# A change to a kernel

A Trainium2 kernel in Tile. Each change is traced through the code before it is run; then its result is given, and at the end why.

## The inputs

From the reference program:

~~~python
D_MODEL = 1024
BATCH = 1
SEQ = 1024
DEPTH = 1
CTX_LEN = 256
GRID_W = 64
D_CONV = 1024
CONV_W = 3
N_HEADS = 8
DK = 64
DV = 128
D_MLSTM = N_HEADS * DV
D_FF = 4 * D_MODEL
CHUNK = 128
N_DIR = 2
N_BRANCH = 2
EPS = 1e-6
STATE_SPLITS = (N_HEADS * DK, D_MLSTM, N_DIR * N_HEADS, N_DIR * N_HEADS)
REST_SPLITS = (N_HEADS * DK, D_MLSTM, D_CONV, D_CONV, D_CONV, N_BRANCH * D_MODEL)
COL_SPLITS = STATE_SPLITS + REST_SPLITS
D_IN = sum(COL_SPLITS)
N_STATE_COLS = sum(STATE_SPLITS)
COL_OFFSETS = tuple(np.cumsum(COL_SPLITS)[:-1].tolist())
STATE_OFFSETS = tuple(np.cumsum(STATE_SPLITS)[:-1].tolist())
F_GATE_OFFSET = N_HEADS * DK + D_MLSTM + N_DIR * N_HEADS
kernel_name = "hybrid_conv_mlstm_prefix_dit"
_drawn_inputs = setup_inputs
def setup_inputs(seed: int = 0) -> dict:
    key = jax.random.key(seed)
    ks = jax.random.split(key, 20)
    def nrm(k, shape, s):
        return jax.random.normal(k, shape, jnp.float32) * s
    b_in = nrm(ks[7], (DEPTH, D_IN), 0.02)
    b_in = b_in.at[:, F_GATE_OFFSET:F_GATE_OFFSET + N_DIR * N_HEADS].add(
        jnp.tile(jnp.linspace(3.0, 6.0, N_HEADS), N_DIR))
    return {
        "x": nrm(ks[0], (BATCH, SEQ, D_MODEL), 1.0),
        "c": nrm(ks[1], (BATCH, D_MODEL), 1.0),
        "ctx": nrm(ks[2], (BATCH, CTX_LEN, D_MODEL), 1.0),
        "c_ctx": nrm(ks[3], (D_MODEL,), 1.0),
        "w_mod": nrm(ks[4], (DEPTH, D_MODEL, 6 * D_MODEL), 0.5 * D_MODEL ** -0.5),
        "b_mod": nrm(ks[5], (DEPTH, 6 * D_MODEL), 0.02),
        "norm1_w": 1.0 + nrm(ks[6], (DEPTH, D_MODEL), 0.02),
        "w_in": nrm(ks[8], (DEPTH, D_MODEL, D_IN), D_MODEL ** -0.5),
        "b_in": b_in,
        "conv_w": nrm(ks[9], (DEPTH, CONV_W, D_CONV), 0.5),
        "mlstm_norm_w": 1.0 + nrm(ks[10], (DEPTH, D_MLSTM), 0.02),
        "w_conv_out": nrm(ks[11], (DEPTH, D_CONV, D_MODEL), D_CONV ** -0.5),
        "w_mlstm_out": nrm(ks[12], (DEPTH, D_MLSTM, D_MODEL), D_MLSTM ** -0.5),
        "w_out": nrm(ks[13], (DEPTH, D_MODEL, D_MODEL), D_MODEL ** -0.5),
        "norm2_w": 1.0 + nrm(ks[14], (DEPTH, D_MODEL), 0.02),
        "w_ff1": nrm(ks[15], (DEPTH, D_MODEL, D_FF), D_MODEL ** -0.5),
        "w_ff2": nrm(ks[16], (DEPTH, D_FF, D_MODEL), D_FF ** -0.5),
        "final_norm_w": 1.0 + nrm(ks[17], (D_MODEL,), 0.02),
    }
def setup_inputs(seed=0):
    import zlib
    import numpy as np
    out = dict(_drawn_inputs(seed))
    spreads = {}
    factors = {'ctx': 24.792,
     'c_ctx': 27.344,
     'norm1_w': 6.798,
     'mlstm_norm_w': 64.0,
     'norm2_w': 48.784,
     'final_norm_w': 8.045,
     'w_mlstm_out': 3.082}
    for name, (base, spread) in spreads.items():
        noise = np.random.default_rng([zlib.crc32(name.encode()), seed]).standard_normal(out[name].shape)
        drawn = base * np.exp(spread * noise) if base else spread * noise
        out[name] = __import__('jax').numpy.asarray(drawn.astype(out[name].dtype))
    for name, factor in factors.items():
        out[name] = (out[name] * factor).astype(out[name].dtype)
    return out
~~~

## The kernel

This version passes the check below. Parts that the changes do not touch are left out, as marked.

~~~python
from contextlib import ExitStack
import concourse.bass as bass
import concourse.tile as tile
from concourse import mybir
from concourse._compat import with_exitstack
F32 = mybir.dt.float32
F32R = mybir.dt.float32r
AF = mybir.ActivationFunctionType
ALU = mybir.AluOpType
PSUM = bass.MemoryType.PSUM
P = 128
D = 1024
KT = 8
T = 1024
TT = 8
NCTX = 2
H = 8
NF = 32
EPS = 1e-6
NPG = 37
NPG2 = 4
PUMP = 1300.0
F32N = (1, 2, 3, 4, 5, 8)
LO_G = (1, 4, 5, 6, 9, 11, 12, 15)
ORDER = (
# ... lines 26 to 32 left out
MOD_RATE = 0.16
YC = 448
U_K, U_Q, U_O, U_X, U_GC, U_GB, U_MA, U_MB = 0, 4, 8, 16, 24, 32, 40, 48
NUNIT = 56
COLS = {}
# ... lines 38 to 41 left out
NCOL = _off
CST = {}
# ... lines 44 to 49 left out
NCST = _off
@with_exitstack
def tile_block(ctx: ExitStack, tc: tile.TileContext, x, cx, w_mod1, w_mod, w_v0, w_v, w_unit, w_conv, w_mls, w_o, w_f1, w_f2, cols_d, rows_d, cst_d, out):
# ... lines 53 to 55 left out
        def __init__(self, e):
            self.e = e
        def __getattr__(self, name):
            f = getattr(self.e, name)
            def call(*a, **kw):
                i = f(*a, **kw)
                if pinned[0]:
                    tc.keep_in_program_order(i)
                return i
            return call
    V, A, G, PE, SY = Engine(nc.vector), Engine(nc.scalar), Engine(nc.gpsimd), Engine(nc.tensor), nc.sync
    cpool = ctx.enter_context(tc.tile_pool(name="cpool", bufs=1))
    dpool = ctx.enter_context(tc.tile_pool(name="dpool", bufs=1, space=bass.MemoryType.DRAM))
    pg = ctx.enter_context(tc.tile_pool(name="pg", bufs=NPG))
    ws = ctx.enter_context(tc.tile_pool(name="ws", bufs=2))
    def store(dst, src):
        nc.gpsimd.dma_start(dst, src)
    def dma(dst, src, pin=True):
        i = SY.dma_start(dst, src)
        if pin:
            tc.keep_in_program_order(i)
    uid = [0]
    def nm(s):
        uid[0] += 1
        return f"{s}_{uid[0]}"
    def page(shape, dt=F32, name="pg"):
        return pg.tile(shape, dt, tag="pg", name=nm(name))
    def half(name):
        return ws.tile([P, 512], F32, tag="half", name=nm(name), bufs=4)
    cols = cpool.tile([P, NCOL], F32, name="cols")
    cst0 = cpool.tile([P, NCST0], F32, name="cst0")
    cst1 = page([P, NCST - NCST0], name="cst1")
    def col(name, i=0, n=1):
        o = COLS[name][0] + i
        return cols[:, o : o + n]
    def C(name):
        o, n = CST[name]
        if o < NCST0:
            return cst0[:, o : o + n]
        return cst1[:, o - NCST0 : o - NCST0 + n]
    ident, flip = C("ident"), C("flip")
    mask = C("mask").rearrange("p (d t) -> p d t", d=2)
    def split(src, hi, lo, eng_hi=None, eng_lo=None, pin=False):
        p, pinned[0] = pinned[0], pinned[0] or pin
        V.tensor_copy(hi, src) if eng_hi is V else A.activation(hi, src, AF.Copy)
        (eng_lo or G).tensor_tensor(lo, src, hi.bitcast(F32), op=ALU.subtract)
        pinned[0] = p
    def load_w_now(src, eng_lo=None, eng_hi=None):
        n = 1024
        st = ws.tile([P, n], F32, tag="wst", name=nm("wst"))
        dma(st, src, pin=False)
        hi = ws.tile([P, n], F32R, tag="whi", name=nm("whi"))
        lo = ws.tile([P, n], F32R, tag="wlo", name=nm("wlo"))
        split(st, hi, lo, eng_hi, eng_lo)
        return hi, lo
    stream, ready = [], []
    def fetch(n=1):
        while stream and len(ready) < n:
            ready.append(load_w_now(*stream.pop(0)))
    def take():
        fetch(1)
        w = ready.pop(0)
        fetch(1)
        return w
    pumps = []
    credit = [0.0]
    def pump_one():
        while pumps:
            try:
                next(pumps[0])
                return
            except StopIteration:
                pumps.pop(0)
    def pump(ns):
        credit[0] += ns
        while credit[0] >= PUMP:
            credit[0] -= PUMP
            pump_one()
    def keep(f):
        def call(*a, **kw):
            p, pinned[0] = pinned[0], True
            f(*a, **kw)
            pinned[0] = p
        return call
    def drain():
        while pumps:
            pump_one()
    dma(cols, cols_d)
    ps_es = ExitStack()
    wm = ps_es.enter_context(tc.tile_pool(name="wm", bufs=2))
    psg = ctx.enter_context(tc.tile_pool(name="psg", bufs=3, space=PSUM))
    psm = ps_es.enter_context(tc.tile_pool(name="psm", bufs=1, space=PSUM))
    psg2, turn = [], [0]
    def bank(tag="g"):
        if tag == "g":
            pool = psg
            if psg2:
                pool = (psg, psg2[0])[turn[0] % 8 > 2]
                turn[0] += 1
            return pool.tile([P, 512], F32, tag="g", name=nm("psg"))
        return psm.tile([P, 512], F32, tag=tag, name=nm("ps" + tag), bufs=2 if tag == "o" else 1)
    sig = cpool.tile([P, 16], F32, name="sig")
    A.activation(sig, col("c2", 0, 16), AF.Sigmoid)
    sil = cpool.tile([P, 8, 2], F32, name="sil")
    V.tensor_tensor(sil, col("c2", 0, 16).rearrange("p (v k) -> p k v", v=2), sig.rearrange("p (v k) -> p k v", v=2), op=ALU.mult)
    silr = cpool.tile([P, 8, 4], F32R, name="silr")
    V.tensor_copy(silr[:, :, 0:2], sil)
    V.tensor_tensor(silr[:, :, 2:4], sil, silr[:, :, 0:2].bitcast(F32), op=ALU.subtract)
    sil4 = cpool.tile([P, 8, 4], F32, name="sil4")
    V.memset(sil4, 0.0)
    V.tensor_copy(sil4[:, :, 0:2], sil)
    eps_c = cpool.tile([P, 1], F32, name="eps_c")
# ... lines 168 to 170 left out
    def wide(st, eng_hi=None, eng_lo=None):
        hi, lo = page([P, 1024], F32R, "whi"), page([P, 1024], F32R, "wlo")
        split(st, hi, lo, eng_hi, eng_lo, pin=True)
        return hi, lo
    def load_wide(src, **kw):
        st = page([P, 1024], name="wst")
        dma(st, src)
        return wide(st, **kw)
    def load_wide_s(src, **kw):
        st = ws.tile([P, 1024], F32, tag="wst", name=nm("wst"))
        dma(st, src)
        return wide(st, **kw)
    dma(cst0, cst_d[:, :NCST0])
    def rstd_of(xt, scratch):
        ss = ws.tile([P, 1], F32, tag="ss", name=nm("ss"))
        keep(A.activation)(scratch, xt, AF.Square, accum_out=ss)
        sd = ws.tile([P, 1], F32, tag="sd", name=nm("sd"))
        A.activation(sd, ss, AF.Sqrt, bias=eps_c, scale=1.0 / D)
        rs = ws.tile([P, 1], F32, tag="rs", name=nm("rs"))
        V.reciprocal(rs, sd)
        return rs
    def transposed(tiles, k):
        b = bank(("m0", "o", "m1", "o")[k % 4])
        for j, t in enumerate(tiles):
            PE.transpose(b[:, j * P : (j + 1) * P], xs[t][:, k * P : (k + 1) * P], ident)
        return b[:, : len(tiles) * P]
    comb = ws.tile([4, 2], F32, tag="comb", name="comb", bufs=1)
# ... lines 198 to 200 left out
    mod1 = cpool.tile([P, 2, 2, 8], F32, name="mod1")
    bmod1 = col("bmod", 0, 16).rearrange("p (s k) -> p s k", s=2)
    def mod_load(n):
        w = page([P, 1024], name="wmod")
        dma(w, w_mod1[n // 2, n % 2])
        if n in F32N:
            return [(sil4, w)]
        hi, lo = [page([P, 1024], F32R, t_) if n % 2 else ws.tile([P, 1024], F32R, tag=t_, name=nm(t_)) for t_ in ("whi", "wlo")]
        A.activation(hi, w, AF.Copy)
        lows["o", n] = lambda: (G if n in LO_G else V).tensor_tensor(lo, w, hi.bitcast(F32), op=ALU.subtract)
        return [(silr, hi), (silr, lo)]
    def mod_rows(k):
        b = bank("o")[0:4, 0:256]
        for n in (2 * k, 2 * k + 1):
            ops = loads.pop(n)
            for j in range(4):
                for i, (a, w_) in enumerate(ops):
                    PE.matmul(b, a[:, 4 * (n % 2) + j, :], w_[:, j * 256 : j * 256 + 256], start=n % 2 == 0 and j == 0 and i == 0, stop=n % 2 == 1 and j == 3 and i == len(ops) - 1)
        return b
    def mod_cols(k, r):
        for s_ in range(2):
            PE.matmul(mcol[:, 4 * k + 2 * s_ : 4 * k + 2 * s_ + 2], r[:, s_ * P : (s_ + 1) * P], comb, start=True, stop=True)
        V.tensor_tensor(mod1[:, :, :, k], mcol[:, 4 * k : 4 * k + 4].rearrange("p (s v) -> p v s", s=2), bmod1[:, :, k][:, None, :].to_broadcast([P, 2, 2]), op=ALU.add)
        V.tensor_scalar(mod1[:, :, 1, k], mod1[:, :, 1, k], 1.0, col("n1", k), op0=ALU.add, op1=ALU.mult)
    hh_ = [page([P, T], F32R, "hh") for _ in range(KT)]
    hl_ = [page([P, T], F32R, "hl") for _ in range(KT)]
    def modulate(src, hi, sh, sc, i, keep=None):
        tmp = keep if keep is not None else half("mtmp")[:, : src.free_size()]
        if i % 2 and keep is None:
            A.activation(tmp, src, AF.Identity, bias=sh, scale=sc)
        else:
            V.tensor_scalar(tmp, src, sc, sh, op0=ALU.mult, op1=ALU.add)
        if hi is not None:
            A.activation(hi, tmp, AF.Copy)
        return tmp
    def modulate_split(src, hi, lo, sh, sc, i, keep=None):
        tmp = modulate(src, hi, sh, sc, i, keep)
        if hi is not None:
            (G if i % 2 else V).tensor_tensor(lo, tmp, hi.bitcast(F32), op=ALU.subtract)
    def cs_(k):
        return slice((k % 4) * 256, (k % 4) * 256 + 256)
    PASS = ((0, 0), (0, 1), (1, 0))
    def gemm_unit(w, act, rate=1.0):
        o = [bank(), bank()]
        for hf in range(2):
            for k in range(KT):
                for i, (a, b) in enumerate(PASS):
                    PE.matmul(o[hf], w[a][:, k * P : (k + 1) * P], act[b][k][:, hf * 512 : hf * 512 + 512], start=k == 0 and i == 0, stop=k == KT - 1 and i == 2)
                pump(650 * rate)
        return o
    hT = (hh_, hl_)
    def gemm_k(w, act, hf, o, k):
        for i, (a, b) in enumerate(PASS):
            for w_, o_ in zip(w, o):
                PE.matmul(o_, w_[a][:, k * P : (k + 1) * P], act[b][k][:, hf * 512 : hf * 512 + 512], start=k == 0 and i == 0, stop=k == KT - 1 and i == 2)
    def gemm_half(w, act, hf, o):
        for k in range(KT):
            gemm_k(w, act, hf, o, k)
    kb8 = cpool.tile([P, 4], F32, name="kb8")
    V.tensor_scalar(kb8, col("unit_b", U_K, 4), 0.125, None, op0=ALU.mult)
    def evac_k(p, kT, o, hf):
        A.activation(kT[:, hf * 512 : hf * 512 + 512], o, AF.Identity, bias=kb8[:, p : p + 1], scale=0.125)
    def evac_q(p, q2, o, hf):
        for hh in range(2):
            for dd in range(2):
                A.activation(
                    q2[hf][dd * 64 : dd * 64 + 64, hh, :], o[hh * 64 : hh * 64 + 64, :],
                    AF.Identity, bias=col("unit_b", U_Q + p)[hh * 64 : hh * 64 + 64, :],
                )
# ... lines 270 to 280 left out
    gb = wm.tile([P, 32], F32, name="gb", bufs=1)
    dma(gb, rows_d[0:1, 1024:1056].to_broadcast([P, 32]))
    gz = wm.tile([P, 2, 160], F32, tag="e", name="gz", bufs=3)
    def v_out(p):
        vb = wm.tile([P, 256], F32, tag="vb", name=nm("vb"), bufs=1)
        dma(vb, rows_d[0:1, p * 256 : p * 256 + 256].to_broadcast([P, 256]), pin=p == 0)
        va = [page([P, 2, 4, 129], name="va") for _ in range(2)]
        vc = wm.tile([P, 2, 2, 129], F32, tag="vc", name=nm("vc"), bufs=1)
        for t_ in (*va, vc):
            G.memset(t_[:, :, :, 128:129], 1.0)
        return va, vc, vb
    def load_v0(i):
        kn = min(3, KT - 3 * i)
        st = ws.tile([P, 1024], F32, tag="wst", name=nm("v0s"))[:, :864].rearrange("p (k n) -> p k n", n=288)
        dma(st[:, :kn, :], w_v0[:, 3 * i : 3 * i + kn, :])
        hi, lo = [ws.tile([P, 3, 288], F32R, tag=t_, name=nm(t_)) if i < 2 else page([P, 3, 288], F32R, t_) for t_ in ("whi", "wlo")]
        A.activation(hi[:, :kn, :], st[:, :kn, :], AF.Copy)
        lows["b", i] = lambda: V.tensor_tensor(lo[:, :kn, :], st[:, :kn, :], hi[:, :kn, :].bitcast(F32), op=ALU.subtract)
        return [(hi[:, k, :], lo[:, k, :]) for k in range(kn)]
    def begin_v(p):
        wts = []
        fetch(2)
        for _ in range(2):
            hi, lo = [w.rearrange("p (k n) -> p k n", n=256) for w in ready.pop(0)]
            wts += [(hi[:, k, :], lo[:, k, :]) for k in range(4)]
            fetch(1)
        return *v_out(p), wts, 256
    def chunk_v(p, c, vs):
        _, _, _, wts, n = vs
        o = bank()
        for k in range(KT):
# ... lines 312 to 316 left out
            for i, (a, b) in enumerate(((0, 0), (0, 1), (1, 0))):
                PE.matmul(o[:, :n], acts[a], wts[k][b], start=k == 0 and i == 0, stop=k == KT - 1 and i == 2)
            if k % 4 == 3:
                pump(1300)
        return o
    def chunk_out(p, c, vs, o):
        va, vc, vb, _, _ = vs
        dst = va[c // 4][:, :, c % 4, 0:128] if c < 8 else vc[:, :, c - 8, 0:128]
        V.tensor_tensor(dst, o[:, 0:256].rearrange("p (h v) -> p h v", h=2), vb.rearrange("p (h v) -> p h v", h=2), op=ALU.add)
        if p == 0:
            for i in range(2):
                gd_ = (gz[:, i, 0:128].rearrange("p (d c h) -> p d c h", d=2, c=8)[:, :, c] if c < 8 else gz[:, i, 128:160].rearrange("p (d c h) -> p d c h", d=2, c=2)[:, :, c - 8])
                s_ = slice(i * 16, i * 16 + 16)
                V.tensor_tensor(gd_, o[:, 256 + i * 16 : 272 + i * 16].rearrange("p (d h) -> p d h", d=2), gb[:, s_].rearrange("p (d h) -> p d h", d=2), op=ALU.add)
    def proj_v(p):
        vs = begin_v(p)
        for c in (8, 9, 0, 1, 2, 3, 4, 5, 6, 7):
            chunk_out(p, c, vs, chunk_v(p, c, vs))
            if c == 5:
                fetch(1)
        return vs[:2]
    def proj_k(p):
# ... lines 339 to 346 left out
        for k in range(KT):
            for i, (a, b) in enumerate(PASS):
                PE.matmul(o[:, :256], w[a][:, k * P : (k + 1) * P], (hch, hcl)[b][k // 4][:, cs_(k)], start=k == 0 and i == 0, stop=k == KT - 1 and i == 2)
        pump(2600)
        A.activation(kcT, o[:, :256], AF.Identity, bias=kb8[:, p : p + 1], scale=0.125)
        return kT, kcT
    def proj_q(p):
        q2 = [page([P, 2, 512], name="q2") for _ in range(2)]
        o = gemm_unit(take(), hT)
        for hf in range(2):
            evac_q(p, q2, o[hf], hf)
        return q2
    gt = {n_: cpool.tile([P, 160 if n_ == "a" else 128], F32, name="gt_" + n_) for n_ in ("a", "wk", "gd")}
    ga = gt["a"]
    gv = {n_: t_[:, 0:128].rearrange("p (d c h) -> p d c h", d=2, c=8) for n_, t_ in gt.items()}
    wkc = cpool.tile([P, 2, 2, 8], F32, name="wkc")
    md = cpool.tile([P, 8, 8], F32, name="md")
    hsT = [None] * H
    nmd = dpool.tile([2, P, P], F32, name="nmd")
    nmv = nmd.rearrange("i (d c h) t -> i d c h t", d=2, c=8)
    def gates():
        IF = cst1[:, 0:256]
# ... lines 369 to 372 left out
        def small(n):
            i = next(i for i in range(3) if used[i] + n <= 1024)
            used[i] += n
            return sm[i][:, used[i] - n : used[i]]
# ... lines 377 to 417 left out
        at = small(128)
# ... lines 419 to 474 left out
    wqz = [wm.tile([P, 2, 2, 128], F32, name=f"wqz{i}", bufs=1) for i in range(2)]
    for t_ in wqz:
        G.memset(t_, 0.0)
    def mlstm(p, va, vc, kT, kcT, q2):
        h0 = 2 * p
        cs = [page([P, 2, 4, 129], name="cs") for _ in range(2)]
        def C_(t, c):
            return t[c // 4][:, :, c % 4, :]
        def weighted_k(src, wk):
            kt_ = bank("u")
            PE.transpose(kt_[:, 0:128], src, ident)
            kw = wm.tile([P, 2, 2, 64], F32, tag="kw", name=nm("kw"))
            V.tensor_tensor(
                kw, kt_[:, 0:128].rearrange("p (h k) -> p h k", h=2)[:, :, None, :].to_broadcast([P, 2, 2, 64]),
                wk.rearrange("p d h -> p h d")[:, :, :, None].to_broadcast([P, 2, 2, 64]), op=ALU.mult)
            return kw.rearrange("p h d k -> p h (d k)")
# ... lines 491 to 509 left out
        def prep(c):
            e = wm.tile([P, 2, 2, 128], F32, tag="e", name=nm("e"), bufs=3)
            dma(e, nmv[0, :, c, h0 : h0 + 2, :].unsqueeze(0).to_broadcast([P, 2, 2, 128]), pin=False)
            w = wm.tile([P, 2, 128], F32, tag="w", name=nm("w"))
# ... lines 514 to 524 left out
        def scores(c, e):
            sd = []
            for hh in range(2):
                lo_ = slice(hh * 64, hh * 64 + 64)
                mt = bank(("m0", "m1")[hh])
                PE.matmul(mt[:, 0:128], kT[lo_, c * P : (c + 1) * P], q2[c // 4][lo_, hh, (c % 4) * P : (c % 4) * P + P], start=True, stop=True)
                sdt = wm.tile([P, 2, 128], F32, tag="sdt", name=nm("sdt"), bufs=3)
                keep(V.tensor_tensor)(sdt, mt[:, None, 0:128].to_broadcast([P, 2, 128]), e[:, :, hh], op=ALU.mult)
                sd.append(sdt)
            return sd
# ... lines 535 to 545 left out
        ssq = wm.tile([P, 2, 8], F32, tag="ssq", name=nm("ssq"), bufs=2)
        for c in range(8):
# ... lines 548 to 561 left out
            for hh in range(2):
                o2 = ots[hh][:, 0:258].rearrange("p (d v) -> p d v", d=2)
                dn = wm.tile([P, 2], F32, tag="dn", name=nm("dn"))
                V.tensor_tensor(dn, o2[:, :, 128], gv["gd"][:, :, c, h0 + hh], op=ALU.max)
                V.scalar_tensor_tensor(dn, o2[:, :, 128], -1.0, dn, op0=ALU.mult, op1=ALU.max)
                rcp = wm.tile([P, 2], F32, tag="rcp", name=nm("rcp"))
# ... lines 568 to 571 left out
                sq = wm.tile([P, 128], F32, tag="sq", name=nm("sq"), bufs=1)
# ... lines 573 to 594 left out
    TILES = (range(4), range(4, 8), range(8, 10))
    def feat(g, k):
        v, sl = (0, slice(g * 512, g * 512 + 512)) if g < 2 else (1, cs_(k))
        hi, lo = (hh_[k], hl_[k]) if g < 2 else (hch[k // 4], hcl[k // 4])
        return hi[:, sl], lo[:, sl], mod1[:, v, 0, k : k + 1], mod1[:, v, 1, k : k + 1]
    def load(t):
        xs[t] = page([P, D], name="x")
        dma(xs[t], x[t * P : (t + 1) * P, :] if t < 8 else cx[(t - 8) * P : (t - 7) * P, :])
    def square(t):
        xh = page([P, D], name="xh")
        ss = ws.tile([P, 1], F32, tag="ss", name=nm("ss"))
        A.activation(xh, xs[t], AF.Square, accum_out=ss)
        sd = ws.tile([P, 1], F32, tag="sd", name=nm("sd"))
        A.activation(sd, ss, AF.Sqrt, bias=eps_c, scale=1.0 / D)
        made["h", t] = xh, sd
    def hat(t):
        xh, sd = made.pop(("h", t))
        rs = ws.tile([P, 1], F32, tag="rs", name=nm("rs"))
        V.reciprocal(rs, sd)
        V.tensor_scalar(xh, xs[t], rs, None, op0=ALU.mult)
        xs[t] = xh
    def item(i):
# ... lines 617 to 647 left out
        elif op == "w":
            st = ws.tile([P, 1024], F32, tag="wst", name=nm("wst"))
# ... lines 650 to 681 left out
    def evac2(o, f):
        for hf in range(2):
            f(o[hf], slice(hf * 512, hf * 512 + 512))
# ... lines 685 to 690 left out
        def f(b, s):
            sg = half("sg")
            A.activation(sg, b, AF.Sigmoid, bias=col("unit_b", U_O + h))
            V.tensor_tensor(sg, sg, hsT[h][:, s], op=ALU.mult)
            split(sg, hi[:, s], lo[:, s], eng_lo=V)
# ... lines 696 to 701 left out
    B = (Bh, Bl)
    ps_es.close()
    psg2.append(ctx.enter_context(tc.tile_pool(name="psg2", bufs=5, space=PSUM)))
    pg2 = ctx.enter_context(tc.tile_pool(name="pg2", bufs=NPG2))
    def page2(shape, dt=F32, name="pg2"):
        return pg2.tile(shape, dt, tag="pg2", name=nm(name))
    def gated(mu, act, n, f, rate=0.0):
        om = gemm_unit(take(), hT, rate)
        sg = [half("sg") for _ in range(2)]
        for hf in range(2):
            A.activation(sg[hf], om[hf], AF.Sigmoid, bias=col("unit_b", mu + n))
        oy = gemm_unit(take(), act, rate)
        for hf in range(2):
            f(oy[hf], sg[hf], slice(hf * 512, hf * 512 + 512))
    m2 = cpool.tile([P, 4, 8], F32, name="m2")
    ones_r = pg2.tile([P, P], F32R, tag="ones", name="ones_r", bufs=1)
    V.tensor_copy(ones_r, C("ones"))
    def mod_rest():
        for s in range(4):
            acc = page([P, D], name="macc")
            for k in range(KT):
                st = pg2.tile([P, D], F32, tag="mst", name=nm("mst"), bufs=1)
# ... lines 724 to 743 left out
    def grow(s, bs=None):
        g = page([P, D], name="grow")
        for hf in range(2):
            b = bs[hf] if bs else bank()
            for k in range(4):
                PE.transpose(b[:, k * P : (k + 1) * P], m2[:, s, 4 * hf + k : 4 * hf + k + 1].to_broadcast([P, P]), ident)
            A.copy(g[:, hf * 512 : hf * 512 + 512], b)
        return g
# ... lines 752 to 758 left out
    def split_a():
        hi, lo = page([P, T], F32R, "Ah"), page([P, T], F32R, "Al")
        split(Af.pop(0), hi, lo)
        Ah.append(hi)
        Al.append(lo)
# ... lines 764 to 784 left out
        def f(b, sg, s):
            V.tensor_tensor(sg, b, sg, op=ALU.mult)
            G.tensor_tensor(t2[n][:, s], t2[n][:, s], sg, op=ALU.add)
        gated(U_MA, (Ah, Al), n, f)
    Mp = {}
    for hf in range(2):
        for n in range(KT):
            if n % 2 == 0:
                Mp[hf, n // 2] = page([P, 2, 512], F32R, "Mh"), page([P, 2, 512], F32R, "Ml")
            hi, lo = Mp[hf, n // 2]
            split(t2[n][:, hf * 512 : hf * 512 + 512], hi[:, n % 2], lo[:, n % 2], eng_lo=V if n % 2 else G)
    g1 = grow(0)
    x1 = [None] * TT
    x1s = dpool.tile([TT, P, D], F32, name="x1s")
    f0 = [page([P, 2, 512], name="f0") for _ in range(4)]
    f1 = []
    ops = {}
    def feat2(fs, k):
        return fs[k // 2][:, k % 2, :]
    def part(i, k):
        return ops[i, k]
    def operand(i, src, later=False, **kw):
        todo = []
        for k in range(0, 4, 2):
            hi, lo = page([P, 2, 512], F32R, "oh"), page([P, 2, 512], F32R, "ol")
            for j in range(2):
                ops[i, k + j] = hi[:, j, :], lo[:, j, :]
                todo.append(lambda k=k, j=j: split(src(k + j), *part(i, k + j), eng_lo=V, **({n: e[j] for n, e in kw.items()})))
                if not later:
                    todo.pop(0)()
        return todo
    def out_proj(tg, hf, besides=()):
        s_ = slice(hf * 512, hf * 512 + 512)
        bs = [bank() for _ in range(4)]
        for q in range(4):
            w = take()
            for kk in range(2):
                k = 2 * q + kk
                for j, b in enumerate(bs):
                    t = 4 * tg + j
                    for i, (a_, w_) in enumerate(PASS):
                        PE.matmul(b, Mp[tg, k // 2][a_][:, k % 2, j * P : (j + 1) * P], w[w_][:, kk * 512 : kk * 512 + 512], start=k == 0 and i == 0, stop=k == KT - 1 and i == 2)
            if besides:
                besides[q]()
        for j, b in enumerate(bs):
            t = 4 * tg + j
            tmp = half("otmp")
            keep(V.tensor_tensor)(tmp, b, g1[:, s_], op=ALU.mult)
            (G if j % 2 else V).tensor_tensor(x1[t][:, s_], x1[t][:, s_], tmp, op=ALU.add)
    def norm2(tg):
        hats = []
        for t in range(4 * tg, 4 * tg + 4):
            xh = page([P, D], name="xh")
            rs = rstd_of(x1[t], xh)
            V.tensor_scalar(xh, x1[t], rs, None, op0=ALU.mult)
            hats.append(xh)
            store(x1s[t], x1[t])
        return hats
    def h2_feature(hats, fs, k, b, e=None):
        for j, xh in enumerate(hats):
            PE.transpose(b[:, j * P : (j + 1) * P], xh[:, k * P : (k + 1) * P], ident)
        sh, sc = m2[:, 1, k : k + 1], m2[:, 2, k : k + 1]
        if k >= 4 or e is A:
            A.activation(feat2(fs, k), b, AF.Identity, bias=sh, scale=sc)
        else:
            V.tensor_scalar(feat2(fs, k), b, sc, sh, op0=ALU.mult, op1=ALU.add)
    def load_x1(tg):
        for t in range(4 * tg, 4 * tg + 4):
            x1[t] = page2([P, D], name="x1") if t < NPG2 else page([P, D], name="x1")
            dma(x1[t], x[t * P : (t + 1) * P, :])
    NP = NF // 2
    EARLY = 3
    fq = [dpool.tile([NP, P, n], F32, name=f"fq{i}") for i, n in enumerate((512, 1024, 1024, 1024))]
    raw, aw = {}, {}
    homes = {}
    def home(n_, i, n, make, dt=F32, shape=(P, 1024)):
        if (n_, i % n) not in homes:
            homes[n_, i % n] = make(list(shape), dt, n_)
        return homes[n_, i % n]
    def in_ws(shape, dt, name):
        return ws.tile(shape, dt, tag=name, name=nm(name))
    def in_mst(shape, dt, name):
        return pg2.tile(shape, dt, tag="mst", name=nm(name), bufs=1)
    def load_row(p, n, own=False):
        if p >= EARLY:
            st = home("wst" if p % 2 else "wst2", n >= NP, 2, (lambda s_, d_, n_: in_ws(s_, d_, "wst")) if p % 2 else page)
        else:
            st = page([P, 1024], name="wst") if own else in_ws([P, 1024], F32, "wst")
        dma(st, w_f1[n], pin=False)
        raw.setdefault(p, []).append(st)
    def load_pair(p):
        for n in (p, p + NP):
            load_row(p, n)
    L, R = slice(0, 512), slice(512, 1024)
    def first_row(p):
        hi, lo = [home(t_, p, 2, in_ws, F32R) if p >= EARLY else page([P, 1024], F32R, t_) for t_ in ("whi", "wlo")]
        split(raw[p][0], hi, lo, eng_lo=V)
        aw[p, "a"] = hi, lo
    def sums(p):
        a, c = raw.pop(p)
        V.tensor_tensor(a[:, L], a[:, L], c[:, L], op=ALU.subtract)
        V.tensor_tensor(c[:, L], c[:, L], c[:, R], op=ALU.add)
        V.tensor_tensor(c[:, R], c[:, R], a[:, L], op=ALU.subtract)
        V.tensor_tensor(a[:, R], a[:, R], c[:, R], op=ALU.subtract)
        aw[p, "f"] = c, a
    def second_block(p):
        c = raw[p][1]
        t = home("a22", p, 2, page, F32R, (P, 2, 512)) if p else page([P, 2, 512], F32R, "a22")
        split(c[:, R], t[:, 0], t[:, 1], eng_lo=V)
        aw[p, "d"] = t[:, 0], t[:, 1]
    def sums_row(p, i):
        n_ = ("s12", "s34")[i]
        if p == 1:
            hi, lo = in_ws([P, 1024], F32R, "whi"), in_ws([P, 1024], F32R, "wlo")
        else:
            hi, lo = [home(t_, i, 2, page2, F32R) for t_ in ("sh", "sl")]
        split(aw[p, "f"][i], hi, lo, eng_lo=V)
        aw[p, n_] = hi, lo
    def second_row(p):
        for i in range(2):
            sums_row(p, i)
    FACTOR = {1: ("a", 0, "B11"), 2: ("a", 4, "B21"), 3: ("s34", 4, "B22"), 4: ("d", 0, "T4"), 5: ("s12", 0, "T1"), 6: ("s12", 4, "T2"), 7: ("s34", 0, "T3")}
    def product(p, m, o, more=False, last=True):
        n_, k0, b_ = FACTOR[m]
        w = aw[p, n_]
        for k in range(4):
            act = part(b_, k)
            for i, (a, b) in enumerate(PASS):
                keep(PE.matmul)(o, w[a][:, (k0 + k) * P : (k0 + k + 1) * P], act[b], start=not more and k == 0 and i == 0, stop=last and k == 3 and i == 2, skip_group_check=True)
    load_x1(0)
    out_proj(0, 0)
    load_x1(1)
    out_proj(0, 1)
    for n in (0, NP):
        load_row(0, n, own=True)
    hats = norm2(0)
    out_proj(1, 0, (lambda: first_row(0), lambda: load_row(1, 1, own=True), lambda: second_block(0), lambda: (sums(0), second_row(0))))
    for k in range(KT):
        h2_feature(hats, f0, k, bank())
    load_row(1, 1 + NP, own=True)
    load_row(2, 2, own=True)
    out_proj(1, 1, (
        lambda: (first_row(1), second_block(1)),
        lambda: operand("B11", lambda k: feat2(f0, k), eng_hi=(A, V)),
        lambda: (first_row(2), raw.pop(2), sums(1)),
        lambda: operand("B21", lambda k: feat2(f0, 4 + k), eng_hi=(A, V)),
    ))
    pinned[0] = True
    hats = norm2(1)
    fb = [bank() for _ in range(8)]
    fturn = [0]
    def fbank():
        fturn[0] += 1
        return fb[(fturn[0] - 1) % 8]
    us, xb, wb, fc, fd, after = {}, {}, {}, {}, {}, {}
    def m1(p):
        xb[p] = fbank()
        product(p, 1, xb[p])
        us[p] = half("u2")
        A.copy(us[p], xb[p])
    def m2_(p):
        product(p, 2, xb[p], more=True)
        fc[p] = home("fc", p, 2, page) if p >= EARLY else page([P, 1024], name="fc")
        A.activation(fc[p][:, L], xb.pop(p), AF.Relu)
    def m6(p):
        y = fbank()
        product(p, 6, y)
        V.tensor_tensor(us[p], y, us[p], op=ALU.add)
    def m7(p):
        wb[p] = fbank()
        product(p, 7, wb[p])
    def m5(p):
        z, c = fbank(), fc[p]
        product(p, 5, z)
        fd[p] = home("fd", 0, 1, page) if p >= EARLY - 1 else page([P, 1024], name="fd")
        V.tensor_tensor(c[:, R], z, us[p], op=ALU.add)
        V.tensor_tensor(fd[p][:, R], wb[p], c[:, R], op=ALU.add)
    def m3(p):
        v, c = fbank(), fc[p]
        product(p, 3, v)
        V.tensor_tensor(c[:, R], v, c[:, R], op=ALU.add)
        A.activation(c[:, R], c[:, R], AF.Relu)
        A.activation(c, c, AF.Square)
        store(fq[0][p], c[:, L])
    def m4(p):
        w_, c, d = wb.pop(p), fc.pop(p), fd.pop(p)
        product(p, 4, w_, more=True)
        after[p] = w_, c, d
    def end_d(p):
        w_, c, d = after[p]
        V.tensor_tensor(d[:, L], w_, us.pop(p), op=ALU.add)
        A.activation(d, d, AF.Relu)
        A.activation(d, d, AF.Square)
        store(fq[1][p], d)
    def end_f(p):
        _, c, d = after.pop(p)
        g_, h_ = home("f12", 0, 1, page), home("f34", 0, 1, in_mst)
        V.tensor_tensor(g_[:, L], c[:, R], d[:, R], op=ALU.add)
        V.tensor_tensor(g_[:, R], g_[:, L], c[:, L], op=ALU.subtract)
        store(fq[2][p], g_)
        V.tensor_tensor(h_[:, L], c[:, L], c[:, R], op=ALU.subtract)
        V.tensor_tensor(h_[:, R], d[:, L], g_[:, R], op=ALU.subtract)
        store(fq[3][p], h_)
    for p in range(EARLY):
        m1(p)
    m2_(0)
    f1 += [page([P, 2, 512], name="f1") for _ in range(4)]
    t2f = [page([P, 2, 512], name="t2f") for _ in range(2)]
    b12, b22, t1, t4, t2_ = (lambda k: feat2(f1, k)), (lambda k: feat2(f1, 4 + k)), (lambda k: feat2(f0, k)), (lambda k: feat2(f0, 4 + k)), (lambda k: feat2(t2f, k))
    parts_ = operand("T2", t2_, later=True)
    for k in range(4):
        for j in (k, 4 + k):
            h2_feature(hats, f1, j, fb[EARLY + (2 * k + j // 4) % (8 - EARLY)], A)
        V.tensor_tensor(t1(k), b12(k), t1(k), op=ALU.subtract)
        V.tensor_tensor(t2_(k), b22(k), t1(k), op=ALU.subtract)
        if k:
            parts_.pop(0)()
    parts_.pop(0)()
    load_row(2, 2)
    load_row(2, 2 + NP)
    m2_(1)
    m2_(2)
    sums_row(1, 0)
    for k in range(4):
        V.tensor_tensor(b12(k), b22(k), b12(k), op=ALU.subtract)
    operand("T3", b12)
    m6(0)
    sums_row(1, 1)
    m6(1)
    m7(0)
    operand("T1", t1)
    m7(1)
    operand("B22", b22)
    m5(0)
    for k in range(4):
        V.tensor_tensor(t4(k), t4(k), t2_(k), op=ALU.subtract)
    m5(1)
    operand("T4", t4)
    second_block(2)
    sums(2)
    m3(0)
    sums_row(2, 0)
    sums_row(2, 1)
    load_pair(3)
    m3(1)
    m4(0)
    end_d(0)
    end_f(0)
    m4(1)
    X, Y = fb[0:4], fb[4:8]
    SRC = {1: (0, 0), 2: (1, 0), 4: (1, 1), 5: (2, 0), 6: (2, 1), 7: (3, 0), 3: (3, 1)}
    wq = {}
    def quarter(q, k, dst=None):
        if dst is None:
            if k % 2 == 0:
                wq[q, k // 2] = page([P, 2, 512], name="wq")
            dst = wq[q, k // 2][:, k % 2, :]
        r = (k + NP * (q // 2)) * P
        dma(dst, w_f2[r : r + P, (q % 2) * 512 : (q % 2) * 512 + 512])
    def wblock(q, k):
        return wq[q, k // 2][:, k % 2, :]
    def ring(n_, i, dt, n=4):
        return home("2" + n_, i, n, lambda s_, d_, _: (in_ws if i % n < 2 else page)(s_, d_, n_), dt)
    steps = [(m, k) for m in (1, 5, 2, 6, 7, 3, 4) for k in range(NP)]
    sums2, made2 = {}, {}
    def gather(i):
        m, k = steps[i]
        st = ring("wst", i, F32, 6)
        t_, h_ = SRC[m]
        dma(st[:, L], fq[t_][k][:, h_ * 512 : h_ * 512 + 512])
        b = st[:, R]
        if m == 1:
            quarter(0, k)
            b = wblock(0, k)
        elif m == 5:
            quarter(1, k, b)
            V.tensor_tensor(wblock(0, k), b, wblock(0, k), op=ALU.subtract)
            b = wblock(0, k)
        elif m == 2:
            quarter(2, k, b)
        elif m == 6:
            quarter(3, k)
            V.tensor_tensor(wblock(0, k), wblock(3, k), wblock(0, k), op=ALU.subtract)
            b = wblock(0, k)
        elif m == 7:
            quarter(1, k, b)
            V.tensor_tensor(b, wblock(3, k), b, op=ALU.subtract)
        elif m == 3:
            b = wblock(3, k)
        else:
            quarter(2, k, b)
            V.tensor_tensor(b, b, wblock(0, k), op=ALU.subtract)
        sums2[i] = st, b
    def prepare(i):
        m, k = steps[i]
        st, b = sums2.pop(i)
        hi, lo = ring("whi", i, F32R), ring("wlo", i, F32R)
        if m in (2, 7, 4):
            split(st, hi, lo, eng_lo=V)
        else:
            split(st[:, L], hi[:, L], lo[:, L], eng_lo=V)
            split(b, hi[:, R], lo[:, R], eng_lo=V)
        made2[i] = hi, lo
    def step(i, ts, o, more):
        m, k = steps[i]
        ab = made2[i]
        for j in ts:
            for n_, (a, b) in enumerate(PASS):
                keep(PE.matmul)(o[j], ab[a][:, j * P : (j + 1) * P], ab[b][:, R], start=not more and k == 0 and n_ == 0, stop=k == NP - 1 and n_ == 2, skip_group_check=True)
    CUT = 288
    last_banks = Y[2][:, :CUT], Y[3][:, : 512 - CUT]
    def last_tile(i, c):
        m, k = steps[i]
        ab = made2[i]
        cols_ = slice(512, 512 + CUT) if c == 0 else slice(512 + CUT, 1024)
        for n_, (a, b) in enumerate(PASS):
            keep(PE.matmul)(last_banks[c], ab[a][:, 3 * P : 4 * P], ab[b][:, cols_], start=k == 0 and n_ == 0, stop=k == NP - 1 and n_ == 2, skip_group_check=True)
    AHEAD = 3
    def four(name):
        t = [page2([P, 2, 512], name=name) for _ in range(2)]
        return [t[j // 2][:, j % 2, :] for j in range(4)]
    def gated_sum(t, s, o, u=None):
        tmp = []
        def first():
            tmp.append(half("ftmp"))
            V.tensor_tensor(tmp[0], o, u if u is not None else g2[:, s], op=ALU.add if u is not None else ALU.mult)
        steps_ = [first]
        if u is not None:
            steps_.append(lambda: V.tensor_tensor(tmp[0], tmp[0], g2[:, s], op=ALU.mult))
        steps_.append(lambda: V.tensor_tensor(x1[t][:, s], x1[t][:, s], tmp[0], op=ALU.add))
        return steps_
    def load_rows(ts):
        for t in ts:
            x1[t] = page([P, D], name="x1")
            dma(x1[t], x1s[t])
    def finish(t):
        y = page([P, D], name="y")
        rs = rstd_of(x1[t], y)
        V.scalar_tensor_tensor(y, x1[t], rs, fw, op0=ALU.mult, op1=ALU.mult)
        store(out[t * P : (t + 1) * P, :], y)
    for p in range(2, NP):
        n = p + 1 if p + 1 < NP else None
        if n and n + 1 < NP:
            load_pair(n + 1)
        if p < EARLY:
            first_row(n)
            second_block(n)
        end_d(p - 1)
        if p >= EARLY:
            m1(p)
            end_f(p - 1)
        m6(p)
        if n and p >= EARLY:
            first_row(n)
            second_block(n)
        if p >= EARLY:
            m2_(p)
        if n:
            sums(n)
            if p < EARLY:
                end_f(p - 1)
        else:
            for i in range(AHEAD):
                gather(i)
                prepare(i)
            gather(AHEAD)
        m7(p)
        m5(p)
        if n:
            sums_row(n, 0)
        m3(p)
        if n:
            sums_row(n, 1)
        m4(p)
    end_d(NP - 1)
    LAST = 4
    tail = len(steps) - LAST
    later = []
    for i in range(tail):
        m, k = steps[i]
        if i + AHEAD + 1 < len(steps):
            gather(i + AHEAD + 1)
        prepare(i + AHEAD)
        o = Y if m in (5, 6, 3) else X
        if m == 4:
            step(i, range(3), o, True)
            for c in range(2):
                last_tile(i, c)
        else:
            step(i, range(4), o, m == 2)
        if i == 1:
            end_f(NP - 1)
            ua, ub = four("ua"), four("ub")
        if i == 3:
            g2 = grow(3, Y[0:2])
            fw = page([P, D], name="fw")
            dma(fw, rows_d[0:1, 1056:2080].to_broadcast([P, D]))
        if m == 2 and k == 0:
            load_rows(range(4))
        if m == 6 and k == 8:
            load_rows(range(4, 8))
        for _ in range(2 if m == 3 else 1):
            if later:
                later.pop(0)()
        if k == NP - 1:
            assert not later
            if m == 1:
                for j in range(4):
                    A.copy(ua[j], X[j])
            elif m == 5:
                later += [lambda j=j: V.tensor_tensor(ub[j], Y[j], ua[j], op=ALU.add) for j in range(4)]
            elif m == 2:
                for j in range(4):
                    later += gated_sum(j, L, X[j])
            elif m == 6:
                later += [lambda u=u, j=j: V.tensor_tensor(u[j], Y[j], u[j], op=ALU.add) for j in range(4) for u in (ua, ub)]
            elif m == 7:
                for j in range(4):
                    later += gated_sum(4 + j, R, X[j], ub[j])
                later += gated_sum(7, L, X[3], ua[3])
                for j in range(3):
                    later += gated_sum(4 + j, L, ua[j])
            elif m == 3:
                a, b, c, d = [gated_sum(j, R, Y[j], ub[j]) for j in (2, 3, 0, 1)]
                a.pop(0)()
                b.pop(0)()
                later += a + b + c + d
    prepare(len(steps) - 1)
    for f in later:
        f()
    for j in range(4):
        t = 4 + j
        cuts = (0, 512) if j < 3 else (0, CUT, 512)
        n = len(cuts)
        y, xf = page([P, D], name="y"), page([P, D], name="xf")
        ss = ws.tile([P, 4], F32, tag="ss4", name=nm("ss4"))
        A.activation(y[:, R], x1[t][:, R], AF.Square, accum_out=ss[:, 0:1])
        V.tensor_scalar(ss[:, 0:1], ss[:, 0:1], 1.0 / D, EPS, op0=ALU.mult, op1=ALU.add)
        G.tensor_tensor(xf[:, R], x1[t][:, R], fw[:, R], op=ALU.mult)
        for c in range(1, n):
            s = slice(cuts[c - 1], cuts[c])
            w = cuts[c] - cuts[c - 1]
            for i in range(tail, len(steps)):
                if j < 3:
                    step(i, (j,), X, True)
                else:
                    last_tile(i, c - 1)
            tmp = half("ftmp")[:, :w]
            V.tensor_tensor(tmp, X[j] if j < 3 else last_banks[c - 1], g2[:, s], op=ALU.mult)
            V.tensor_tensor(x1[t][:, s], x1[t][:, s], tmp, op=ALU.add)
            A.activation(y[:, s], x1[t][:, s], AF.Square, accum_out=ss[:, c : c + 1])
            if c + 1 < n:
                V.tensor_scalar(ss[:, c : c + 1], ss[:, c : c + 1], 1.0 / D, ss[:, c - 1 : c], op0=ALU.mult, op1=ALU.add)
            V.tensor_tensor(xf[:, s], x1[t][:, s], fw[:, s], op=ALU.mult)
        for t_ in ((0, 1), (2,), (3,), ())[j]:
            finish(t_)
        rs = ws.tile([P, 2], F32, tag="rs2", name=nm("rs2"))
        A.activation(rs[:, 0:1], ss[:, n - 1 : n], AF.Sqrt, bias=ss[:, n - 2 : n - 1], scale=1.0 / D)
        V.reciprocal(rs[:, 1:2], rs[:, 0:1])
        yc = YC if t == TT - 1 else D
        A.activation(y[:, :yc], xf[:, :yc], AF.Copy, scale=rs[:, 1:2])
        if yc < D:
            V.tensor_scalar(y[:, yc:], xf[:, yc:], rs[:, 1:2], None, op0=ALU.mult)
        dma(out[t * P : (t + 1) * P, :], y, pin=False)
def _layout(i):
    import numpy as np
    def units(w):
        k, n = w.shape
        return np.ascontiguousarray(w.reshape(KT, P, n // P, P).transpose(2, 1, 0, 3).reshape(n // P, P, KT * P))
    def colv(v):
        return v.reshape(-1, P).T
    w_in, b_in = i["w_in"][0], i["b_in"][0]
    o = {}
    o["x"] = i["x"][0]
    o["cx"] = i["ctx"][0]
    wm_ = i["w_mod"][0]
    o["w_mod1"] = wm_[:, : 2 * D].reshape(2, 4, P, 2, KT, P).transpose(4, 0, 2, 1, 3, 5).reshape(KT, 2, P, 1024)
    o["w_mod"] = wm_[:, 2 * D :]
    wv = w_in[:, 512:1536]
    v0 = np.concatenate([wv[:, 0:256], w_in[:, 1536:1568]], axis=1)
    o["w_v0"] = v0.reshape(KT, P, 288).transpose(1, 0, 2)
    o["w_v"] = wv[:, 256:].reshape(KT, P, 3, 256).transpose(2, 1, 0, 3).reshape(3, P, KT * 256)
    reg = [(0, 512), (1568, 512), (2080, 1024), (3104, 1024), (4128, 1024), (5152, 1024), (6176, 2048)]
    o["w_unit"] = units(np.concatenate([w_in[:, s : s + n] for s, n in reg], axis=1))
    o["w_conv"] = units(i["w_conv_out"][0])
    o["w_mls"] = units(i["w_mlstm_out"][0])
    o["w_o"] = i["w_out"][0].reshape(4, 2, P, 2, 512).transpose(3, 0, 2, 1, 4).reshape(2, 4, P, 1024)
    o["w_f1"] = units(i["w_ff1"][0])
    o["w_f2"] = i["w_ff2"][0]
    bm = i["b_mod"][0].reshape(6, D)
    parts = {
        "unit_b": colv(np.concatenate([b_in[s : s + n] for s, n in reg])),
        "n1": colv(i["norm1_w"][0]), "n2": colv(i["norm2_w"][0]), "mn": colv(i["mlstm_norm_w"][0]),
        "cw": colv(i["conv_w"][0].reshape(-1)),
        "bmod": colv(bm.reshape(-1)),
        "c2": np.concatenate([colv(i["c"][0]), colv(i["c_ctx"])], axis=1),
    }
    o["cols"] = np.concatenate([parts[n] for n in COLS], axis=1)
    o["rows"] = np.concatenate([b_in[512:1568], i["final_norm_w"]])[None, :]
    r = np.arange(P)
    eye = np.eye(P)
    d_, c_, h_ = r // 64, (r // 8) % 8, r % 8
    j_ = np.where(d_ == 0, c_, 7 - c_)
    s, t = r[:, None], r[None, :]
    dh = np.arange(16)
    rc = np.arange(32)
    def rows128(a):
        return np.concatenate([a, np.zeros((P - a.shape[0], a.shape[1]))], axis=0)
    sel = (d_ * 8 + h_)[:, None] == dh[None, :]
    selc = ((rc // 16) * 8 + rc % 8)[:, None] == dh[None, :]
    comb = np.zeros((P, 2))
    comb[[0, 2], 0] = 1
    comb[[1, 3], 1] = 1
    cst = {
        "ident": eye, "ident2": eye, "flip": eye[::-1], "dsel": (d_[:, None] == d_[None, :]) * 1.0,
        "t2": (r[:, None] % 64 == np.arange(64)[None, :]) * 1.0,
        "tri": np.concatenate([s <= t, s >= t], axis=1) * 1.0,
        "e": (j_[:, None] == np.arange(8)[None, :]) * 1.0,
        "sel": sel * 1.0, "selt": rows128(sel.T * 1.0), "selc": rows128(selc * 1.0), "selct": rows128(selc.T * 1.0),
        "ec": rows128(((rc // 8) % 2)[:, None] == np.arange(2)[None, :]),
        "mask": np.concatenate([np.where(s <= t, 0.0, -3e38), np.where(s >= t, 0.0, -3e38)], axis=1),
        "comb": comb, "ones": np.ones((P, P)),
    }
    o["cst"] = np.concatenate([cst[n] for n in CST], axis=1).astype(np.float32)
    return {k: np.ascontiguousarray(v) for k, v in o.items()}
def kernel(**inputs):
    import numpy as _np
    import concourse.bacc as _bacc
    import concourse.tile as _tile
    from concourse import mybir as _mybir
    from concourse.bass_utils import run_bass_kernel_spmd as _run
    nc = _bacc.Bacc("TRN2", target_bir_lowering=False, num_devices=1)
    arrays, args = {}, []
    for name, a in _layout({k: _np.asarray(v) for k, v in inputs.items()}).items():
        arrays[f"in_{name}_dram"] = a
        args.append(nc.dram_tensor(f"in_{name}_dram", a.shape, _mybir.dt.from_np(a.dtype), kind="ExternalInput").ap())
    args.append(nc.dram_tensor("out_0_dram", (T, D), F32, kind="ExternalOutput").ap())
    with _tile.TileContext(nc) as tc:
        tile_block(tc, *args)
    r = _run(nc, [arrays], core_ids=[0])
    return r.results[0]["out_0_dram"].reshape(1, T, D)
~~~

## The check

Each version is built for the chip and then run in the instruction-level simulator with its race detector on. The run must end, and the outputs must be finite and agree with the reference within bounds. A version can fail by a data race, a semaphore race, a deadlock, NaN or inf, wrong values, a read of memory that it has not written, or a refusal by the build. The simulator fills memory that was never written with NaN and refuses most reads of bytes that still belong to an earlier tile. Tile gives a tile its slot at its first write; tiles of one tag take their slots in the order in which the code first writes them, while other ready work may be reordered; a deadlock over slots is found when the kernel is built. The race detector takes semaphore waits and drains, with what follows from them, as order. Queue order serves between TensorE's matmuls and transposes, except in the row-tile case below; on another engine it does not order a compute instruction's write after an earlier compute instruction's read, whatever the distance. It also counts as data races, when nothing orders them, two engines on one PSUM bank and 32-partition quadrant, reads included; two matmuls from different row tiles of one tiling mode into one bank and quadrant; and two Pool instructions in which different Q7 cores both read or both write the same 16 partitions, the cores being counted from each operand's start partition. A wait on an engine's compute instruction covers its earlier compute instructions. Most reads of SBUF or PSUM bytes last written under another tensor's name are refused, padding included.

## Change 1, to the kernel above

~~~diff
--- before.py
+++ after.py
@@ -987,7 +987,6 @@
         store(fq[3][p], h_)
     for p in range(EARLY):
         m1(p)
-    m2_(0)
     f1 += [page([P, 2, 512], name="f1") for _ in range(4)]
     t2f = [page([P, 2, 512], name="t2f") for _ in range(2)]
     b12, b22, t1, t4, t2_ = (lambda k: feat2(f1, k)), (lambda k: feat2(f1, 4 + k)), (lambda k: feat2(f0, k)), (lambda k: feat2(f0, 4 + k)), (lambda k: feat2(t2f, k))
@@ -1002,12 +1001,13 @@
     parts_.pop(0)()
     load_row(2, 2)
     load_row(2, 2 + NP)
-    m2_(1)
-    m2_(2)
     sums_row(1, 0)
     for k in range(4):
         V.tensor_tensor(b12(k), b22(k), b12(k), op=ALU.subtract)
+    m2_(0)
     operand("T3", b12)
+    m2_(1)
+    m2_(2)
     m6(0)
     sums_row(1, 1)
     m6(1)
@@ -1022,14 +1022,13 @@
     operand("T4", t4)
     second_block(2)
     sums(2)
+    sums_row(2, 0)
     m3(0)
-    sums_row(2, 0)
     sums_row(2, 1)
     load_pair(3)
     m3(1)
     m4(0)
     end_d(0)
-    end_f(0)
     m4(1)
     X, Y = fb[0:4], fb[4:8]
     SRC = {1: (0, 0), 2: (1, 0), 4: (1, 1), 5: (2, 0), 6: (2, 1), 7: (3, 0), 3: (3, 1)}
@@ -1134,6 +1133,8 @@
             m1(p)
             end_f(p - 1)
         m6(p)
+        if p < EARLY:
+            end_f(p - 2)
         if n and p >= EARLY:
             first_row(n)
             second_block(n)
~~~

### Trace

1. Hunks in order.
- `m2_(0)` leaves its place before `f1`. It touches bank `fb[0]`, rows `aw[0,"a"]` and page `fc[0]`.
- `m2_(0)` now stands before `operand("T3", b12)`, with `m2_(1)` and `m2_(2)` after it. These touch `fb[0..2]`, B21, and the `pg` tag through `fc` and T3.
- `sums_row(2, 0)` moves ahead of `m3(0)`. It touches `home("sh",0)` and `home("sl",0)` in `pg2`.
- `end_f(0)` is removed before `m4(1)` and returns in loop trip p=2 after `m6(2)`, as `end_f(p - 2)`. It touches pages `f12`, `fc[0]`, `fd[0]`, tile `f34` and stores to `fq[2][0]`, `fq[3][0]`.

2. Do the open sums in `fb[0..2]` survive the longer gap? The three `m1` calls take `fb[0]`, `fb[1]`, `fb[2]`. The feature transposes use `fb[EARLY + (2 * k + j // 4) % (8 - EARLY)]`, which is banks 3 to 7. The next `fbank()` is `m6(0)`, giving `fb[3]`. No other TensorE write clears the written-bits of banks 0 to 2, and the later `more=True` matmuls add. This closes on the bank index.

3. Does `m2_` still read the right values? FACTOR 2 is `("a", 4, "B21")`. `ops["B21"]` was split during `out_proj(1, 1)`, and the in-place changes of `f0` do not touch those split pages. `A.copy(us[p], xb[p])` stays before `m2_(p)`, so `us` holds the B11 part alone. Values agree.

4. Do the `pg` slots last up to T3? NPG is 37. While features are made, the live pages are f0 4, f1 4, t2f 2, B11 4, B21 4, first rows of p=0,1,2 6, raw rows of p=1 2, a22 2, hats 4 and the first T2 pair 2, which sum to 34. The second T2 pair is first written after the last hat transpose, so four pages can go first.
At T3, after `m2_(0)`: f0 4, f1 4, t2f 2, T2 4, B11 4, B21 4, rows 4, `fc[0]` 1, one raw page and a22 2 make 30; T3 brings 34. Each later `m2_` frees two row pages for one `fc`. There is room.

5. `sums_row(2, 0)` rewrites `home("sh",0)`, last read as `s12` of p=0 by `m6(0)` and `m5(0)`, both earlier. `m3(0)` reads `s34`, home index 1, rewritten only by `sums_row(2, 1)` after it. Its source `aw[2,"f"][0]` comes from `sums(2)` one line above. Harmless.

6. What does a delayed `end_f(0)` hold? It is the last reader of `fc[0]` and `fd[0]`, and the first writer of `home("f12", 0, 1, page)`. Count `pg` when trip p=2 begins:
- B11, B21, T2, T3, T1, B22, T4, each 4 pages and all read by later trips: 28.
- `home("a22")` indices 0 and 1: 2, giving 30. The separate a22 page of p=0 can go after `m4(0)`.
- `fc[0]`, `fc[1]`, `fc[2]`, separate since p < EARLY: 33.
- `fd[0]`, `fd[1]`, separate since p < EARLY - 1: 35.
f0, f1, t2f, first rows and raw rows 0 and 1 have had their last readers. Row 2's raw tiles are in `ws`.

7. Trip p=2 has n=3 and first runs `load_pair(n + 1)`, which is `load_pair(4)`. For even p, `home("wst2", n >= NP, 2, ... page)` makes two new pages: 37 of 37. `first_row(3)` uses `ws`, and `second_block(3)` reuses a22 index 1. `end_d(1)` and `m6(2)` take no page and free none.
Then `end_f(0)` runs `V.tensor_tensor(g_[:, L], c[:, R], d[:, R], op=ALU.add)`, and `g_` needs a 38th slot.

8. Can any page be released first? `fc[0]` and `fd[0]` await this very call. `fc[1]` and `fd[1]` await `end_f(1)`, which writes the same `g_` later. `fc[2]` awaits `end_f(2)` at p=3. The `wst2`, a22 and operand pages have readers in later trips. The `pin=False` on the load does not help, because first writes of one tag keep code order, so `wst2` takes its slots before `g_`.

9. Does the count disagree with the passing version? There `f12` is first written at 35, making 36; `fc[0]` and `fd[0]` go, leaving 34, and `wst2` brings 36. At T4 the same bookkeeping gives 24 operand pages, f0 2, a22 2, fc 3, fd 2 and T4 4, exactly 37 at most. It fits NPG. Any unseen live page such as `cst1` would only worsen step 7.

10. `end_f(1)` follows `end_f(0)` on the same `g_` and `f34` tiles, and Tile orders those reuses and their stores; nothing racy appears. The omitted lines do not decide the count. The certain fault is the slot cycle: `f12` waits for a page that only its own writer or later instructions can free. The forecast is a deadlock found at build.

Verdict before the run: it deadlocks (chance of passing: 4 in 100).

### Result

The version deadlocked.

~~~text
DeadlockException: Deadlock detected!
Tile f12_1649_9991 (needed by I-9993, InstTensorTensor from kernel.py::61) is waiting for a slot of tag 'pg' of pool 'pg' (bufs=37); all of that tag's slots are held by a22_1557_9416, a22_1642_9889, fc_1619_9723, fc_1624_9749, fc_1625_9763, fd_1636_9855, fd_1637_9874, oh_1561_9449, oh_1563_9455, oh_1570_9523, oh_1572_9529, oh_1611_9639, oh_1613_9641, oh_1620_9725, oh_1622_9731, oh_1628_9807, oh_1630_9813, oh_1632_9831, oh_1634_9837, oh_1638_9877, oh_1640_9883, ol_1562_9450, ol_1564_9456, ol_1571_9524, ol_1573_9530, ol_1612_9640, ol_1614_9642, ol_1621_9726, ol_1623_9732, ol_1629_9808, ol_1631_9 [cut]
If the tiles on a line above must be live at the same time, raise bufs= for their tag or give some of them another tag.
  line 1323, in kernel: with _tile.TileContext(nc) as tc:
~~~

## Trying a fix

Steps 6 to 8 found this: `f12_1649_9991` waits on 37 slots, of which the visible names and step 6's 14 `oh`/`ol` pairs make 35; the cut tail likely holds two `wst2`. Page 38 must be avoided, so trip 2's `load_pair(4)` goes after `end_f(0)`, which keeps its new place.

~~~diff
--- before.py
+++ after.py
@@ -1124,5 +1124,5 @@
     for p in range(2, NP):
         n = p + 1 if p + 1 < NP else None
-        if n and n + 1 < NP:
+        if p >= EARLY and n and n + 1 < NP:
             load_pair(n + 1)
         if p < EARLY:
@@ -1136,4 +1136,5 @@
         if p < EARLY:
             end_f(p - 2)
+            load_pair(n + 1)
         if n and p >= EARLY:
             first_row(n)
~~~

Trip 2 now takes `f12` as page 36, frees `fc[0]` and `fd[0]` to reach 34, and takes two `wst2` pages for 36. `end_f(1)` then frees two before the new `fd`, and later trips count as before. Rows 4 are first read in trip 3, so the later load still precedes its readers. The remaining risk is an ordering or slot fault the first deadlock hid, since the build stopped there. Chance of passing: 90 in 100.

The patched version passed the check.

The pass confirms that the slot cycle is gone and that the delayed `end_f(0)` and `m2_` calls and the early `sums_row(2, 0)` pass together in the simulator; the patched version was not run on a chip. The patch cures the fault. It moves `load_pair(4)` behind `first_row(3)`, `second_block(3)`, `end_d(1)`, `m6(2)` and `end_f(0)`, and it moves nothing else. Calling `end_f(0)` before that load at the trip's start would also fit the count, but would give up its place after `m6(2)`.

## Why change 1 failed

The deciding rule stands in the check: first writes of one tag keep the order of the code. A load that comes first in the code therefore takes its slots first, even when the write behind it is the one that would lead to free pages.

Before the change, `end_f(0)` stood ahead of `m4(1)`, so it had given back `fc[0]` and `fd[0]` before the loop's first load asked for pages.

The build stops while the instructions are being ordered, so no program exists and nothing reaches a chip.

The trace in hindsight. The forecast was right. Steps 6 to 8 decided it, and their counts hold.

Recounted as well: 34 in the feature loop, 30 then 34 at T3, at most 37 at T4, and 36, 34, 36 in the passing kernel.

Step 9 left open whether `cst1` is live. The names are printed in alphabetical order and none stands between `a22` and `fc`, so it holds no slot.

To carry over. When the last reader of pooled pages is moved later, and it also writes a new page of that tag, count the tag's live pages at its new place, including every first write that now comes before it.
